# A change to a kernel

A Trainium2 kernel in raw Bass. Each change is traced through the code before it is run; then its result is given, and at the end why.

## The inputs

From the reference program:

~~~python
D_MODEL = 1024
BATCH = 1
SEQ = 256
DEPTH = 2
DEC_BATCH = 8
DEC_SEQ = 1
PAST_LEN = 2048
PAGE_SIZE = 128
D_CONV = D_MODEL // 2
CONV_W = 3
RET_HEADS = 4
RET_DK = 128
RET_DV = 128
D_RET = RET_HEADS * RET_DK
RET_CHUNK = 128
ROPE_BASE = 10000.0
D_FF = 3584
N_EXPERTS = 8
TOP_K = 2
D_EXPERT = 3584
D_PLE = 256
EPS = 1e-6
N_IN = 3 * D_CONV + 4 * D_RET + 2 * D_MODEL
N_DENSE = (DEPTH + 1) // 2
N_MOE = DEPTH // 2
kernel_name = "hybrid_conv_retention_moe_decoder_step"
_drawn_inputs = setup_inputs
def setup_inputs(seed: int = 0) -> dict:
    key = jax.random.key(seed)
    ks = jax.random.split(key, 32)
    f32 = jnp.float32
    nrm = lambda k, shape, scale: jax.random.normal(k, shape, f32) * scale
    gain = lambda k, shape: 1.0 + 0.02 * jax.random.normal(k, shape, f32)
    return {
        "x_prompt": nrm(ks[0], (BATCH, SEQ, D_MODEL), 1.0),
        "x_sample": nrm(ks[1], (DEC_BATCH, DEC_SEQ, D_MODEL), 1.0),
        "state_conv": nrm(ks[2], (DEPTH, DEC_BATCH, CONV_W - 1, D_CONV), 1.0),
        "state_ret": nrm(ks[3], (DEPTH, DEC_BATCH, RET_HEADS, RET_DK, RET_DV), 0.1),
        "p_prompt": nrm(ks[4], (DEPTH, BATCH, SEQ, D_PLE), 1.0),
        "p_sample": nrm(ks[5], (DEPTH, DEC_BATCH, DEC_SEQ, D_PLE), 1.0),
        "norm_mix_g": gain(ks[6], (DEPTH, D_MODEL)),
        "w_in": nrm(ks[7], (DEPTH, D_MODEL, N_IN), D_MODEL ** -0.5),
        "conv_w": nrm(ks[8], (DEPTH, CONV_W, D_CONV), CONV_W ** -0.5),
        "w_conv_out": nrm(ks[9], (DEPTH, D_CONV, D_MODEL), D_CONV ** -0.5),
        "w_ret_out": nrm(ks[10], (DEPTH, RET_HEADS * RET_DV, D_MODEL), (RET_HEADS * RET_DV) ** -0.5),
        "w_o": nrm(ks[11], (DEPTH, D_MODEL, D_MODEL), D_MODEL ** -0.5),
        "norm_ffn_g": gain(ks[12], (DEPTH, D_MODEL)),
        "w_dense_gu": nrm(ks[13], (N_DENSE, D_MODEL, 2 * D_FF), D_MODEL ** -0.5),
        "w_dense_down": nrm(ks[14], (N_DENSE, D_FF, D_MODEL), D_FF ** -0.5),
        "w_router": nrm(ks[15], (N_MOE, D_MODEL, N_EXPERTS), D_MODEL ** -0.5),
        "w_exp_gu": nrm(ks[16], (N_MOE, N_EXPERTS, D_MODEL, 2 * D_EXPERT), D_MODEL ** -0.5),
        "w_exp_down": nrm(ks[17], (N_MOE, N_EXPERTS, D_EXPERT, D_MODEL), D_EXPERT ** -0.5),
        "norm_ple_g": gain(ks[18], (DEPTH, D_MODEL)),
        "w_ple": nrm(ks[19], (DEPTH, D_PLE, D_MODEL), D_PLE ** -0.5),
        "w_ple_gate": nrm(ks[20], (DEPTH, D_MODEL, D_MODEL), D_MODEL ** -0.5),
        "norm_final_g": gain(ks[21], (D_MODEL,)),
    }
def setup_inputs(seed=0):
    import zlib
    import numpy as np
    out = dict(_drawn_inputs(seed))
    spreads = {}
    factors = {'norm_ple_g': 5.186, 'norm_final_g': 2.73}
    for name, (base, spread) in spreads.items():
        noise = np.random.default_rng([zlib.crc32(name.encode()), seed]).standard_normal(out[name].shape)
        drawn = base * np.exp(spread * noise) if base else spread * noise
        out[name] = __import__('jax').numpy.asarray(drawn.astype(out[name].dtype))
    for name, factor in factors.items():
        out[name] = (out[name] * factor).astype(out[name].dtype)
    return out
~~~

## The kernel

This version passes the check below. Parts that the changes do not touch are left out, as marked.

~~~python
import numpy as np
import concourse.bass as bass
from concourse import mybir
from contextlib import ExitStack
D = 1024
SEQ = 256
NB = 8
T = SEQ + NB
KT = D // 128
DC = 512
NH = 4
DK = 128
DR = NH * DK
DFF = 3584
NE = 8
DEPTH = 2
CW = 3
EPS = 1e-6
PAST = 2048
TT = 88
# ... lines 21 to 23 left out
RING = 3
LINE = 128
C_ID, C_ONE, C_CENT = 0, 128, 256
# ... lines 27 to 29 left out
C_EYE24 = C_KD + NH * 2
C_M1, C_M2 = C_EYE24 + 8, C_EYE24 + 9
C_IOTA = C_EYE24 + 10
C_TRI = C_IOTA + 128
# ... lines 34 to 39 stand in the diff
    c[:, C_ID:C_ID + 128] = np.eye(128)
    c[:, C_ONE:C_ONE + 128] = 1.0
    c[:, C_CENT:C_CENT + 128] = np.eye(128) - 1.0 / DK
    half = DK // 2
    inv = (10000.0 ** (-np.arange(half) / half)).astype(np.float32)
    pos = np.concatenate([np.arange(SEQ), np.full(NB, PAST)]).astype(np.float32)
    ang = (pos[None, :] * inv[:, None]).astype(np.float32).astype(np.float64)
    c[:half, C_COS:C_COS + T] = np.cos(ang)
    c[half:, C_COS:C_COS + T] = np.cos(ang)
    c[:half, C_SIN:C_SIN + T] = np.sin(ang)
    c[half:, C_SIN:C_SIN + T] = -np.sin(ang)
    m = np.arange(128)[:, None]
    l = np.arange(SEQ)[None, :]
    s = DK ** -0.5
    for h in range(NH):
        lg = float(np.log(np.float32(GAMMA[h])))
        d = np.where(l >= m, np.exp(np.maximum(l - m, 0) * lg), 0.0) * s
        c[:, C_DEC + h * SEQ:C_DEC + (h + 1) * SEQ] = d
        for i in range(2):
            c[:, C_KD + 2 * h + i] = np.exp((SEQ - 1 - 128 * i - m[:, 0]) * lg) * s
    c[:24, C_EYE24:C_EYE24 + 8] = np.tile(np.eye(8), (3, 1))
    c[8:16, C_M1] = 1.0
    c[16:24, C_M2] = s
    c[:, C_IOTA:C_IOTA + 128] = np.arange(128)[None, :]
    t = np.arange(TT)
    c[:TT, C_TRI:C_TRI + TT] = (t[:, None] < t[None, :])
    c[:, C_SLOT] = 3 * TT + 1 + np.arange(128)
    c[:TT, C_ROW:C_ROW + 3] = t[:, None] + TT * np.arange(3)[None, :] + 1
    return c
def chunk_bases():
    b, at = [], 0
# ... lines 71 to 81 left out
MOE_TURNS = MOE_CHUNKS // RAW
# ... lines 83 to 89 stand in the diff
        if l == 0:
            rows += [("gu0", 28), ("down0", 8), ("gu1", 28), ("down1", 8)]
        for name, n in rows + [("pw", 8), ("pg", 8)]:
            s[name] = at
# ... lines 94 to 96 left out
TB = tile_bases()
# ... lines 98 to 100 left out
def program(nc, A, O):
# ... lines 102 to 105 left out
    with es:
        def sb(name, shape, dt=F32):
            return es.enter_context(nc.sbuf_tensor(name, shape, dt))
        def sem(name):
            return es.enter_context(nc.semaphore(name))
        raw = sb("raw", [128, RAW, CH])
        whi = sb("whi", [128, CAST, CH], F32R)
        wlo = sb("wlo", [128, CAST, CH], F32R)
        x = sb("x", [128, KT, T])
        xh = sb("xh", [128, KT * T], F32R)
# ... lines 116 to 123 stand in the diff
        us = sb("us", [128, 4, NB])
        cbt = sb("cbt", [128, 4, 18])
        rstd = sb("rstd", [128, T])
        sq = sb("sq", [128, T])
# ... lines 128 to 132 left out
        scr = nc.alloc_sbuf_tensor_at("scr", [128, 20 * T], F32, offset=fr_at + 8 * T * 4)
# ... lines 134 to 138 left out
        PS = es.enter_context(nc.psum_tensor("PS", [128, 8, 512], F32))
        ident = con[:, C_ID:C_ID + 128]
# ... lines 141 to 155 left out
        xht = xh[:, :].rearrange("p (t c) -> p t c", c=T)
# ... lines 157 to 159 left out
        pgt = pg_[:, :].rearrange("p (t c) -> p t c", c=T)
# ... lines 161 to 170 stand in the diff
        ktok, vtok = scr[:, 0:256], scr[:, 256:512]
        sc = scr[:, 512:896]
        vd = fr[0:24, 8 * T + 896:8 * T + 1920].rearrange("p (b e) -> p b e", b=8)
        kraw = scr[0:24, 896:1024]
        kst = fr[0:24, 8 * T + 1920:8 * T + 2048]
        kst128 = fr[:, 8 * T + 1920:8 * T + 2048]
        vd128 = fr[:, 8 * T + 896:8 * T + 1920].rearrange("p (b e) -> p b e", b=8)
# ... lines 178 to 184 stand in the diff
        FIN_BANK = ((3, 4), (5, 6), (7, 0))
        LAST_BANK = (5, 6, 2, 3, 4, 5, 6, 2)
        PG_BANK = (0, 1, 2, 4, 5, 6, 1, 2)
        PW1 = TB[1]["pw"]
# ... lines 189 to 206 left out
        yrow = nc.dram_tensor("expert_rows", (NROW, D), F32, kind="Internal").ap()
        ys = z[:, 4096 + z_skip:4096 + z_skip + D]
        gh, gl = xh[:, 64:64 + D], xl[:, 64:64 + D]
        yh, yl = xh[:, 64 + D:64 + 2 * D], xl[:, 64 + D:64 + 2 * D]
# ... lines 211 to 217 stand in the diff
        vst = wr2[0:24, :]
        lgT = z[0:NE, 2400:2400 + T]
        posm = sb("posm", [TT, 3, ITEMS + 1])
# ... lines 221 to 223 left out
        gidx = sb("gidx", [128, 1], U32)
        sidx = sb("sidx", [128, 1], U32)
        gone = sb("gone", [128, 1])
# ... lines 227 to 235 stand in the diff
        x_ready, xh_ready, xl_ready = sem("x_ready"), sem("xh_ready"), sem("xl_ready")
        pool_chain, dve_chain = sem("pool_chain"), sem("dve_chain")
        sq_ready, stat_ready, root_ready, rstd_ready = (sem("sq_ready"), sem("stat_ready"),
# ... lines 239 to 246 stand in the diff
            sem("score_ready"), sem("sc_ready"), sem("so_ready"), sem("so_sent"))
        kv_outer, s_new = sem("kv_outer"), sem("s_new")
        s_in = [sem("s_in0"), sem("s_in1")]
        s_sent = [sem("s_sent0"), sem("s_sent1")]
# ... lines 251 to 287 left out
        epsb = sb("epsb", [128, 1])
        sgate = sb("sgate", [128, 1])
        eps_done, pprod = sem("eps_done"), sem("pprod")
        raw_half, half_hi = sem("raw_half"), sem("half_hi")
        in_x2, warm_ready, sum_done = sem("in_x2"), sem("warm_ready"), sem("sum_done")
        sqr_done, xg_done = sem("sqr_done"), sem("xg_done")
        SQR = {0: 0, 3: 8, 5: 16, 6: 24}
        scrt = scr[:, :].rearrange("p (t c) -> p t c", c=T)
        def sq_tile(norm, j):
            return (pgt if norm in (0, 5) else scrt)[:, j, :]
# ... lines 298 to 302 left out
        def x_at(norm, j):
            if norm == 5:
# ... lines 305 to 311 stand in the diff
        IN_BANK.update({PG0 + 3 + i: 4 + i for i in range(4)})
        IN_BANK.update({PG0 + 7: PG0 % RING, IN1: 4, IN1 + 1: 5, IN1 + 4: 6, IN1 + 5: 7})
        IN_BANK.update({TB[l]["o"] + i: 4 + i for l in range(DEPTH) for i in range(2)})
# ... lines 315 to 362 left out
        def _(sp):
            def load(c, src, turns=0, width=CH):
                if not (isinstance(turns, int) and c + RAW * turns < RAW):
                    sp.wait_ge(lo_done, (turns - 1) * RAW + c + 1)
# ... lines 367 to 380 stand in the diff
                b = CB[l]
# ... lines 382 to 395 stand in the diff
                        load(b["in"] + i, win[:, :, 256 * i:256 * i + 256])
# ... lines 397 to 404 left out
                for i in range(8):
                    at = 3 * DC + 4 * DR + 256 * i
# ... lines 407 to 411 left out
                if l == 0:
                    gu = rows(A["w_dense_gu"][0], 8)
                    dn = A["w_dense_down"][0].rearrange("(k p) n -> p k n", p=128)
                    for hf in range(2):
# ... lines 416 to 418 left out
                        with sp.Fori(0, 2) as it:
                            for s in range(6):
                                at = (s % 2) * DFF + 1792 * hf + 256 * (1 + s // 2)
# ... lines 422 to 450 left out
        def _(pool):
            n_chain = [0]
# ... lines 453 to 471 left out
            def sums(norm):
                tiles = {0: 4, 6: 6}.get(norm, KT)
                for j in range(1, tiles):
# ... lines 475 to 479 left out
                    if j == tiles - 1:
                        ins.then_inc(sq_ready, 1)
# ... lines 482 to 510 stand in the diff
                if l > 0:
                    pool.wait_ge(y_conv, l)
                    pool.wait_ge(cbt_ready, l)
                pool.tensor_tensor(ub[:, :, 2:2 + SEQ], CCt[:, :, 0:SEQ], CHt[:, :, 0:SEQ], ALU.mult).then_inc(u_ready, 1)
# ... lines 515 to 521 stand in the diff
                pool.tensor_copy(new[:, :, :, 0], old[:, :, :, 1]).then_inc(pad_done, 1)
# ... lines 523 to 528 stand in the diff
                pool.wait_ge(tile_taken, t["in"] + 24)
# ... lines 530 to 549 stand in the diff
                pool.tensor_tensor(Qt, Qt, Gt, ALU.mult).then_inc(og_ready, 1)
                pool.wait_ge(a_gated, 8 * (l + 1))
                for j in range(KT):
                    pool.wait_ge(tile_taken, t["ret"] + j + 1)
# ... lines 554 to 558 left out
            pool.memset(sq[:, :], 0.0).then_inc(zero_done, 1)
            pool.wait_ge(zero_done, 1)
            for c in range(4):
                pool.dma_start(yrow.rearrange("(p a) f -> p a f", p=98)[:, :, 256 * c:256 * c + 256],
                               sq[0:98, 0:256].unsqueeze(1).to_broadcast([98, 4, 256])).then_inc(yrow_out, 16)
# ... lines 564 to 591 left out
            pool.nop().then_inc(row_go, 1)
            for i in range(3):
                pool.dma_start(hsum[:, i, :], yrow[TT * i:TT * i + TT, :]).then_inc(acc_in, 16)
# ... lines 595 to 601 stand in the diff
        def dense_act(act, cast, root, split_x):
            b, t = CB[0], TB[0]
            def pair(q, c, tile, turns=0):
                gb = ffn_tiles(q)[0]
                cast(c + AHEAD, turns)
                act.wait_ge(tile_taken, tile + 2 + 12 * turns)
                nc.scalar.activation(gb, gb, ACT.Silu).then_inc(f_silu, 1)
                cast(c + 1 + AHEAD, turns)
            def hi(q, pos, turns=0):
                act.wait_ge(f_act, 1 + q + 3 * turns)
                dst = frt[:, ds(turns * 6 + 2 * pos, 2), :]
                nc.scalar.activation(dst, ffn_tiles(q)[2], ACT.Copy).then_inc(f_hi, 1)
# ... lines 614 to 634 left out
        def ple_act(act, cast, root, split_x, square, l, turns=0):
# ... lines 636 to 798 left out
        def _(act):
            def cast(c, turns=0):
# ... lines 801 to 803 left out
                nc.scalar.activation(whi[:, c % CAST, :], raw[:, c % RAW, :], ACT.Copy).then_inc(hi_done, 1)
            def split_x(norm, tiles=range(KT)):
                for j in tiles:
                    act.wait_ge(*x_at(norm, j))
                    nc.scalar.activation((ph2t if norm == 2 else xht)[:, j, :], x[:, j, :], ACT.Copy,
                                         scale=vec[:, GAIN[norm] + j:GAIN[norm] + j + 1]).then_inc(xh_ready, 1)
# ... lines 810 to 812 left out
            def root(norm):
                k = turn_of(norm)
                act.wait_ge(stat_ready, k + 1)
                if k > 0:
# ... lines 817 to 833 stand in the diff
            nc.scalar.activation(whi[:, 0, 1024:CH], raw[:, 0, 1024:CH], ACT.Copy).then_inc(hi_done, 1)
            split_x(0, range(4, 8))
# ... lines 836 to 841 stand in the diff
                if l == 0:
# ... lines 843 to 845 left out
                for i in range(1, 14):
# ... lines 847 to 861 stand in the diff
                        g = gate_tile(n)
                        nc.scalar.activation(g, g, ACT.Sigmoid).then_inc(gsig, 1)
                for s in range(SLOTS):
                    if s < NH:
# ... lines 866 to 872 left out
                        nc.scalar.activation(kst, PS[0:24, 3, 256:384], ACT.Copy, scale=m1).then_inc(ktok_ready, 1)
                        nc.scalar.activation(kraw, PS[0:24, 3, 256:384], ACT.Copy).then_inc(kraw_ready, 1)
# ... lines 875 to 889 left out
                    if s == 0:
                        act.wait_ge(tile_taken, t["conv"])
                    if s < 2:
                        for j in range(4 * s, 4 * s + 4):
                            p = t["conv"] + j
                            act.wait_ge(tile_ready, p + 1)
                            nc.scalar.activation(zt[:, j, :], PS[:, p % RING, 0:T], ACT.Copy).then_inc(tile_taken, 1)
# ... lines 897 to 900 left out
                    if s == 8:
                        act.wait_ge(r32, l + 1)
                        nc.scalar.activation(fr[:, 0:4 * T], Qt, ACT.Copy).then_inc(r_hi, 1)
                sigmoids(9)
# ... lines 905 to 911 stand in the diff
                def take_pw(j):
                    p = t["pw"] + j
                    act.wait_ge(tile_ready, p + 1)
                    nc.scalar.activation(zt[:, 20 + j, :], PS[:, pw_bank(p), 0:T], ACT.Copy).then_inc(tile_taken, 1)
# ... lines 916 to 918 left out
                        m_round(j)
# ... lines 920 to 926 stand in the diff
                split_x(NORM_OF["ffn", l], (7,))
                if l == 0:
                    dense_act(act, cast, root, split_x)
                    act.wait_ge(tile_taken, t["pw"])
# ... lines 931 to 994 left out
        def ple_dve(dve, v, cast, recip, take, split_x, l, turns=0):
# ... lines 996 to 1040 left out
        def moe_dve(dve, v, cast, recip, take, split_x, link, n_chain, newton):
# ... lines 1042 to 1172 left out
            def group(g, m, it=None, back=None, first=False, second=False, ahead=None, fetch=None, tail=False,
                      rows=True, part=None):
# ... lines 1175 to 1216 left out
            def item(it, back, fetch):
                rows = fetch is not None
# ... lines 1219 to 1260 left out
        def _(dve):
            v = nc.vector
            n_chain = [0]
            def link(ins):
                n_chain[0] += 1
                ins.then_inc(dve_chain, 1)
                dve.wait_ge(dve_chain, n_chain[0])
            def cast(c, turns=0):
                dve.wait_ge(hi_done, RAW * turns + c + 1)
                v.tensor_tensor(wlo[:, c % CAST, :], raw[:, c % RAW, :],
                                whi[:, c % CAST, :].bitcast(F32), ALU.subtract).then_inc(lo_done, 1)
            def split_x(n8, norm, j):
                dve.wait_ge(xh_ready, n8 + j + 1)
                hi, lo = (ph2t, pl2t) if norm == 2 else (xht, xlt)
                v.scalar_tensor_tensor(lo[:, j, :], x[:, j, :], vec[:, GAIN[norm] + j:GAIN[norm] + j + 1],
                                       hi[:, j, :].bitcast(F32), ALU.mult, ALU.subtract).then_inc(xl_ready, 1)
            def newton(y, ms, last=None):
# ... lines 1278 to 1283 left out
            def recip(norm):
                k = turn_of(norm)
                dve.wait_ge(root_ready, k + 1)
                v.tensor_scalar(nwt[:, :], PS[:, 3, 0:T], 1.0 / D, EPS, ALU.mult, ALU.add).then_inc(ms_ready, 1)
# ... lines 1288 to 1291 left out
            def take(p, dst, in1, op=ALU.mult, turns12=0):
                dve.wait_ge(tile_ready, p + 1 + turns12)
# ... lines 1294 to 1315 stand in the diff
            for j in range(4, 7):
# ... lines 1317 to 1321 left out
            for l in range(DEPTH):
                b, t = CB[l], TB[l]
                mixn = NORM_OF["in", l]
                def w_in(i):
# ... lines 1326 to 1331 left out
                    for s in range(2):
# ... lines 1333 to 1339 stand in the diff
                    if half == 0:
                        v.tensor_tensor(rtmp[0:64], X[64:128], tab(sin, 64), ALU.mult).then_inc(dve_chain, 1)
                        n_chain[0] += 1
# ... lines 1343 to 1348 left out
                def conv(tap):
# ... lines 1350 to 1382 left out
                for s in range(SLOTS):
                    if 1 <= s < NH + 1:
                        r = 4 * l + s - 1
                        def state(hf):
# ... lines 1387 to 1771 left out
        def _(pe):
            mm = nc.tensor.matmul
            def ready(c, turns=0):
                pe.wait_ge(lo_done, RAW * turns + c + 1)
            def free(p, turns12=0):
                if p in FREE_AFTER:
                    if FREE_AFTER[p] is not None:
                        pe.wait_ge(tile_taken, FREE_AFTER[p])
                elif p >= RING:
                    pe.wait_ge(tile_taken, p - RING + 1 + turns12)
                return PS[:, in_bank(p), 0:T]
# ... lines 1783 to 1788 left out
            def chunk(c, p, nk, nt, ah, al, turns=0, turns12=0, each=None, norm=None, at_tile=0, at_k=None):
                ready(c, turns)
                W = nt * 128
                for n in range(nt):
                    out = free(p + n, turns12)
                    for k in range(nk):
                        if each is not None and n == 0:
                            pe.wait_ge(each[0], each[1][k])
                        at = k * W + n * 128
# ... lines 1798 to 1803 left out
            def chunk_late(c, p, each, norm, ah, al):
                ready(c)
                outs = [free(p), free(p + 1)]
                def some(n, ks):
                    for k in ks:
                        if n == 0:
                            pe.wait_ge(each[0], each[1][k])
                        at = k * 256 + n * 128
# ... lines 1812 to 1820 left out
            def two_late(c, p, each, norm):
                outs = [free(p + n) for n in range(4)]
                def some(n, ks, begins=False):
                    cc, h = c + n // 2, n % 2
                    for k in ks:
                        if n == 0:
                            pe.wait_ge(each[0], each[1][k])
                        at = k * 256 + h * 128
# ... lines 1829 to 1842 left out
            def tiles_hi(c, p, ks, ns, begins=True):
                for k in ks:
                    for n in ns:
                        at = 256 * k + 128 * n
# ... lines 1847 to 1851 left out
            def tile_lo(c, p, n, begins=False):
                for k in range(KT):
                    at = 256 * k + 128 * n
# ... lines 1855 to 1858 left out
                ins.then_inc(tile_ready, 1)
            def first_in():
                p = TB[0]["in"]
                free(p)
                free(p + 1)
                for hf, cast_done in enumerate((half_hi, hi_done)):
# ... lines 1865 to 1871 stand in the diff
                                         x_part[:, k, :], start=done is xh_ready and k == 0, stop=False)
                                if done is xh_ready and k == 0 and n == 0:
# ... lines 1874 to 1882 left out
                tile_lo(1, p + 2, 0, begins=True)
# ... lines 1884 to 1889 stand in the diff
                p = TB[0]["in"] + 2 * i
                ready(i)
                for n in range(2):
                    if i in (3, 4) and 2 * i + n < 9:
                        pe.wait_ge(tile_taken, TB[0]["in"] + 2 * i + n - 5)
                    elif i > 2:
                        pe.wait_ge(tile_taken, p + n - RING + 1)
                    for k in range(KT):
                        at = 256 * k + 128 * n
# ... lines 1899 to 1901 left out
                    ins.then_inc(tile_ready, 1)
            def stat(norm):
                pe.wait_ge(sq_ready, norm + 1)
                if norm > 0:
                    pe.wait_ge(ms_ready, turn_of(norm))
# ... lines 1907 to 1932 stand in the diff
                if l == 0:
# ... lines 1934 to 1958 stand in the diff
                for s in range(SLOTS):
                    if s > 0 and s <= NH:
                        h, r = s - 1, 4 * l + s - 1
# ... lines 1962 to 1969 stand in the diff
                        def outer(hf):
                            mm(PS[:, 7, :].rearrange("p (b e) -> p b e", b=4), kst128, vd128[:, 4 * hf:4 * hf + 4, :],
# ... lines 1972 to 2051 left out
            def final(k):
                if k in (0, 4):
                    pe.wait_ge(tile_taken, TB[1]["pg"] + (6 if k else 5))
# ... lines 2055 to 2064 left out
            pe.wait_ge(tile_taken, TB[1]["pg"] + 7)
            for i, at in enumerate(FIN_AT):
# ... lines 2067 to 2090 stand in the diff
~~~

## The check

Each version is built for the chip and then run in the instruction-level simulator with its race detector on. The run must end, and the outputs must be finite and agree with the reference within bounds. A version can fail by a data race, a semaphore race, a deadlock, NaN or inf, wrong values, a read of memory that it has not written, or a refusal by the build. The simulator fills memory that was never written with NaN and refuses most reads of bytes that still belong to an earlier tile.

## Change 1, to the kernel above

~~~diff
--- before.py
+++ after.py
@@ -34,6 +34,7 @@
 C_ROW = C_TRI + TT
 C_SLOT = C_ROW + 3
 NCONST = C_SLOT + 1
+NSMALL = 80 + DEPTH * 64 + 64
 GAMMA = [1.0 - 2.0 ** (-5.0 - h) for h in range(NH)]
 def constants():
     c = np.zeros((128, NCONST), np.float32)
@@ -83,7 +84,7 @@
 SLOTS = 10
 ITEMS = 3 * NE
 def tile_bases():
-    b, at = [], 10
+    b, at = [], 1
     for l in range(DEPTH):
         s = {}
         rows = [("in", 28), ("conv", 8), ("gate", 16), ("ret", 8), ("o", 8)]
@@ -116,8 +117,10 @@
         xl = sb("xl", [128, KT * T], F32R)
         con = sb("con", [128, NCONST])
         idr = sb("idr", [128, 128], F32R)
-        vec = sb("vec", [128, 80])
-        cst = sb("cst", [128, DEPTH, 4, 16])
+        small = sb("small", [128, NSMALL])
+        vec = small[:, 0:80]
+        cst = small[:, 80:208].rearrange("p (l k c) -> p l k c", l=DEPTH, k=4)
+        wrr = small[:, 208:272]
         ph = sb("ph", [128, 4, T], F32R)
         pl = sb("pl", [128, 4, T], F32R)
         ub = sb("ub", [128, 4, 2 + SEQ])
@@ -161,10 +164,7 @@
         def pg_tile(l, j):
             return pgt[:, j, :] if l == 0 else zt[:, 8 + j, :]
         xtok = z[:, 0:3 * D].rearrange("p (t f) -> p t f", t=3)
-        ptok = scr[0:TT, 0:3 * 512].rearrange("p (t f) -> p t f", t=3)
-        vrow = z[0:56, 4608:4736]
-        wrow = z[0:24, 5760:5888]
-        crow = z[0:16, 4736:4736 + 1024].rearrange("p (l f) -> p l f", l=DEPTH)
+        praw = scr[:, 0:4 * T].rearrange("p (k t) -> p k t", k=4)
         CBt, CCt, CHt = zt[:, 0:4, :], zt[:, 4:8, :], zt[:, 8:12, :]
         Qt, Kt, Vt, Gt = zt[:, 12:16, :], zt[:, 16:20, :], zt[:, 20:24, :], zt[:, 24:28, :]
         rtmp = scr[:, 0:4 * T].rearrange("p (h t) -> p h t", h=4)
@@ -178,7 +178,6 @@
         kv128 = fr[:, 8 * T + 896:8 * T + 2048]
         St = [scr[:, 2112 + 1024 * i:3136 + 1024 * i] for i in range(2)]
         so = scr[:, 4160:4672].rearrange("p (h e) -> p h e", h=4)
-        cout = scr[0:18, 4672:5184]
         diag = scr[0:TT, 1056:2112].rearrange("p (n c) -> p n c", c=TT)
         frs = sb("frs", [128, 3, 3])
         FIN_AT = (0, 128, T - 128)
@@ -211,7 +210,6 @@
         sel = ph[0:TT, 0:2, :].rearrange("p a t -> p (a t)")[:, 0:384].rearrange("p (i s) -> p i s", i=3)
         selT = pl[:, 0, :]
         sgm, aam = z[:, z_skip:z_skip + 512], z[:, z_skip + 512:z_skip + 1024]
-        wrr = sb("wrr", [128, 64])
         rt = z[0:TT, 1600:2200]
         wr2 = sb("wr2", [128, 128], F32R)
         wrh, wrl = wr2[:, 0:64], wr2[:, 64:128]
@@ -227,9 +225,8 @@
         idx = nc.alloc_sbuf_tensor_at("idx", [TT, 3, 8], U32, offset=z_at + 1904 * 4)
         raw_landed = [sem(f"raw_landed{i}") for i in range(RAW)]
         hi_done, lo_done, chunk_begun = sem("hi_done"), sem("lo_done"), sem("chunk_begun")
-        in_con, in_id, in_x, in_wr = sem("in_con"), sem("in_id"), sem("in_x"), sem("in_wr")
-        in_vec, in_crow, in_p, p_ready, p_lo = (sem("in_vec"), sem("in_crow"), sem("in_p"),
-                                                sem("p_ready"), sem("p_lo"))
+        in_con, in_id, in_x = sem("in_con"), sem("in_id"), sem("in_x")
+        in_small, in_p, p_lo = sem("in_small"), sem("in_p"), sem("p_lo")
         tile_ready, tile_taken = sem("tile_ready"), sem("tile_taken")
         idr_done, pad_done = sem("idr_done"), sem("pad_done")
         p_hi = sem("p_hi")
@@ -239,8 +236,7 @@
                                                         sem("root_ready"), sem("rstd_ready"))
         u_ready, y_conv, a32, a_hi, a_lo = (sem("u_ready"), sem("y_conv"), sem("a32"), sem("a_hi"),
                                             sem("a_lo"))
-        cbt_ready, cbT_ready, cout_ready, cout_sent = (sem("cbt_ready"), sem("cbT_ready"),
-                                                       sem("cout_ready"), sem("cout_sent"))
+        cbt_ready, cout_sent = sem("cbt_ready"), sem("cout_sent")
         rope_ready, bank3_ready, vT_ready, ktok_ready, vtok_ready = (
             sem("rope_ready"), sem("bank3_ready"), sem("vT_ready"), sem("ktok_ready"), sem("vtok_ready"))
         score_ready, sc_ready, so_ready, so_sent = (
@@ -305,7 +301,9 @@
                 return moe_done, j + 1
             if norm in (3, 6):
                 return x_ready, 8 * (norm // 3 - 1) + j + 1
-            base = {0: 1, 1: TB[0]["o"], 2: TB[0]["down1"], 4: TB[1]["o"]}[norm]
+            if norm == 0:
+                return (in_x if j < 4 else in_x2), 16
+            base = {1: TB[0]["o"], 2: TB[0]["down1"], 4: TB[1]["o"]}[norm]
             return tile_taken, base + j + 1
         IN_BANK = {TB[0]["in"] + 3: 4, TB[0]["in"] + 4: 5, TB[0]["in"] + 5: 6}
         PG0, IN1 = TB[0]["pg"], TB[1]["in"]
@@ -367,14 +365,6 @@
                 k = src.shape[1] if len(src.shape) == 3 else 1
                 dst = raw[:, c % RAW, 0:width].rearrange("p (k n) -> p k n", k=k)
                 sp.dma_start(dst, src).then_inc(raw_landed[c % RAW], 16)
-            sp.dma_start(con[:, 0:256], A["constants"][:, 0:256]).then_inc(in_id, 16)
-            xp = A["x_prompt"].rearrange("b t f -> (b t) f")
-            xs = A["x_sample"].rearrange("b t f -> (b t) f")
-            sp.dma_start(xtok[0:NB, 2, :], xs).then_inc(in_x, 16)
-            sp.dma_start(xtok[:, 0:2, 0:512], xp.rearrange("(i p) f -> p i f", p=128)[:, :, 0:512]).then_inc(in_x, 16)
-            sp.dma_start(xtok[:, 0:2, 512:1024],
-                         xp.rearrange("(i p) f -> p i f", p=128)[:, :, 512:1024]).then_inc(in_x2, 16)
-            sp.wait_ge(in_id, 16)
             def rows(w, nk):
                 return w.rearrange("(k p) n -> p k n", p=128)[:, 0:nk, :]
             for l in range(DEPTH):
@@ -382,14 +372,16 @@
                 win = rows(A["w_in"][l], 8)
                 if l == 0:
                     for i in range(14):
-                        if i == 1:
-                            sp.wait_ge(in_x2, 16)
                         if 2 <= i < RAW:
                             sp.wait_ge(raw_landed[i - 2], 16)
+                        if i == 2:
+                            sp.dma_start(con[:, 0:256], A["constants"][:, 0:256]).then_inc(in_id, 16)
                         if i == 4:
                             sp.dma_start(con[:, 256:], A["constants"][:, 256:]).then_inc(in_con, 16)
                         if i == 0:
                             for hf, landed in enumerate((raw_half, raw_landed[0])):
+                                sp.dma_start(x[:, 4 * hf:4 * hf + 4, :],
+                                             A["x_tiles"][:, 4 * hf:4 * hf + 4, :]).then_inc((in_x, in_x2)[hf], 16)
                                 sp.dma_start(raw[:, 0, 1024 * hf:1024 * hf + 1024].rearrange("p (k n) -> p k n", k=4),
                                              win[:, 4 * hf:4 * hf + 4, 0:256]).then_inc(landed, 16)
                             continue
@@ -482,29 +474,21 @@
                         pool.wait_ge(sq_ready, norm + 1)
                     else:
                         link(ins)
-            pp = A["p_prompt"].rearrange("l b t f -> (b t) l f")
-            ps_ = A["p_sample"].rearrange("l b t f -> (b t) l f")
             pool.memset(ub[:, :, 0:2], 0.0).then_inc(pad_done, 1)
             pool.wait_ge(pad_done, 1)
             sums(0)
-            for i in range(2):
-                pool.dma_start(ptok[:, i, :].rearrange("p (l f) -> p l f", l=2), pp[TT * i:TT * i + TT]).then_inc(in_p, 16)
-            pool.dma_start(ptok[0:80, 2, :].rearrange("p (l f) -> p l f", l=2), pp[2 * TT:SEQ]).then_inc(in_p, 16)
-            pool.dma_start(ptok[80:88, 2, :].rearrange("p (l f) -> p l f", l=2), ps_).then_inc(in_p, 16)
-            pool.dma_start(wrr[:, :].rearrange("p (k n) -> p k n", n=NE), A["w_router"][0].rearrange("(k p) n -> p k n", p=128)).then_inc(in_wr, 16)
+            pool.dma_start(praw, A["p_tiles"]).then_inc(in_p, 16)
             for l in range(DEPTH):
                 t = TB[l]
                 if l > 0:
                     pool.wait_ge(chunk_begun, CB[l]["in"] + 1)
                     pool.wait_ge(so_sent, 16 * l)
-                    pool.wait_ge(cout_sent, 32 * l)
                 def load_state(h):
                     r = 4 * l + h
                     if r >= 2:
                         pool.wait_ge(s_sent[r % 2], 16 * (r // 2))
                         pool.wait_ge(bank3_ready, 6 * l + h + 1 if h >= 2 else 6 * l - 6 + h + 5)
-                    pool.dma_start(St[r % 2].rearrange("p (b e) -> p b e", b=8),
-                                   A["state_ret"][l, :, h, :, :].rearrange("b d e -> d b e")).then_inc(s_in[r % 2], 16)
+                    pool.dma_start(St[r % 2], A["state_tiles"][l, h]).then_inc(s_in[r % 2], 16)
                 load_state(0)
                 load_state(1)
                 pool.wait_ge(tile_taken, t["in"] + 12)
@@ -515,7 +499,7 @@
                 pool.tensor_tensor(us[:, :, :], CCt[:, :, SEQ:T], CHt[:, :, SEQ:T], ALU.mult).then_inc(u_ready, 1)
                 pool.wait_ge(u_ready, 2 * l + 2)
                 if l > 0:
-                    pool.wait_ge(cbT_ready, l)
+                    pool.wait_ge(cout_sent, 16 * l)
                 new = cbt[:, :, 2:18].rearrange("p k (b w) -> p k b w", w=2)
                 old = cst[:, l, :, :].rearrange("p k (b w) -> p k b w", w=2)
                 pool.tensor_copy(cbt[:, :, 0:2], ub[:, :, SEQ:SEQ + 2]).then_inc(pad_done, 1)
@@ -523,6 +507,7 @@
                 pool.tensor_copy(new[:, :, :, 1], us[:, :, :]).then_inc(pad_done, 1)
                 pool.wait_ge(pad_done, 1 + 3 * (l + 1))
                 pool.nop().then_inc(cbt_ready, 1)
+                pool.dma_start(O["conv_tiles"][l], cbt[:, :, :]).then_inc(cout_sent, 16)
                 pool.wait_ge(y_conv, l + 1)
                 pool.tensor_tensor(CHt, CBt, CCt, ALU.mult).then_inc(a32, 1)
                 pool.wait_ge(rope_ready, 2 * l + 2)
@@ -530,20 +515,16 @@
                 for n, X in enumerate((Kt, Vt)):
                     pool.tensor_copy(sq[:, 96 * n:96 * n + 96].rearrange("p (h c b) -> p h c b", h=NH, c=3),
                                      X[:, :, SEQ:T].unsqueeze(2).to_broadcast([128, NH, 3, NB])).then_inc(kv_rows, 1)
-                pool.wait_ge(p_ready, 1)
+                pool.wait_ge(p_lo, 1)
                 pool.memset(kv128.bitcast(F32), 0.0).then_inc(kv_zero, 1)
-                pool.wait_ge(cout_ready, l + 1)
-                pool.dma_start(O["conv_prompt"][l, 0, :, :], cout[0:2, :]).then_inc(cout_sent, 16)
-                pool.dma_start(O["conv_sample"][l].rearrange("b w c -> (b w) c"), cout[2:18, :]).then_inc(cout_sent, 16)
                 for h in range(NH):
                     r = 4 * l + h
                     pool.wait_ge(s_new, 2 * r + 2)
-                    pool.dma_start(O["ret_sample"][l, :, h, :, :].rearrange("b d e -> d b e"),
-                                   St[r % 2].rearrange("p (b e) -> p b e", b=8)).then_inc(s_sent[r % 2], 16)
+                    pool.dma_start(O["state_tiles"][l, h], St[r % 2]).then_inc(s_sent[r % 2], 16)
                     if h + 2 < NH:
                         load_state(h + 2)
                 pool.wait_ge(so_ready, 4 * l + 4)
-                pool.dma_start(O["ret_prompt"][l, 0, :, :, :].rearrange("h d e -> d h e"), so).then_inc(so_sent, 16)
+                pool.dma_start(O["ret_tiles"][l], so).then_inc(so_sent, 16)
                 pool.wait_ge(oc_ready, l + 1)
                 pool.tensor_tensor(rtmp, Qt, Qt, ALU.mult).then_inc(osq_ready, 1)
                 pool.wait_ge(gsilu_ready, l + 1)
@@ -595,7 +576,7 @@
                 pool.wait_ge(acc_in, 16 * i + 16)
             sums(5)
             sums(6)
-            pool.wait_ge(cout_sent, 32 * DEPTH)
+            pool.wait_ge(cout_sent, 16 * DEPTH)
             pool.wait_ge(so_sent, 16 * DEPTH)
             for i in range(2):
                 pool.wait_ge(s_sent[i], 16 * 2 * DEPTH)
@@ -817,17 +798,11 @@
                     act.wait_ge(rstd_ready, k)
                 nc.scalar.activation(sq_root[:, :], PS[:, 3, 0:T], ACT.Sqrt, bias=epsb[:, :],
                                      scale=1.0 / D).then_inc(root_ready, 1)
-            act.dma_start(vrow[0:16, :], A["norm_mix_g"].rearrange("l (k p) -> (l k) p", p=128)).then_inc(in_vec, 16)
-            act.dma_start(vrow[16:32, :], A["norm_ffn_g"].rearrange("l (k p) -> (l k) p", p=128)).then_inc(in_vec, 16)
-            act.dma_start(vrow[32:48, :], A["norm_ple_g"].rearrange("l (k p) -> (l k) p", p=128)).then_inc(in_vec, 16)
-            act.dma_start(vrow[48:56, :], A["norm_final_g"].rearrange("(k p) -> k p", p=128)).then_inc(in_vec, 16)
-            act.dma_start(wrow, A["conv_w"].rearrange("l w (k p) -> (l w k) p", p=128)).then_inc(in_crow, 16)
-            act.dma_start(crow, A["state_conv"].rearrange("l b w c -> (b w) l c")).then_inc(in_crow, 16)
-            act.wait_ge(in_id, 16)
-            nc.scalar.activation(idr[:, :], ident, ACT.Copy).then_inc(idr_done, 1)
+            act.dma_start(small[:, :], A["small_tiles"]).then_inc(in_small, 16)
             act.wait_ge(eps_done, 1)
-            act.wait_ge(tile_taken, 1)
-            split_x(0, range(0, 4))
+            nc.scalar.activation(sgate[:, :], epsb[:, :], ACT.Copy)
+            act.wait_ge(in_small, 16)
+            split_x(0, range(0, 3))
             act.wait_ge(raw_half, 16)
             nc.scalar.activation(whi[:, 0, 0:1024], raw[:, 0, 0:1024], ACT.Copy).then_inc(half_hi, 1)
             act.wait_ge(raw_landed[0], 16)
@@ -836,6 +811,8 @@
             cast(1)
             for j in range(KT):
                 square(0, j)
+            act.wait_ge(in_id, 16)
+            nc.scalar.activation(idr[:, :], ident, ACT.Copy).then_inc(idr_done, 1)
             for l in range(DEPTH):
                 b, t = CB[l], TB[l]
                 mixn = NORM_OF["in", l]
@@ -847,15 +824,12 @@
                     if l > 0 or i > 1:
                         cast(b["in"] + i + AHEAD)
                     if l == 0 and i == 5:
-                        act.wait_ge(p_ready, 1)
-                        nc.scalar.activation(ph[:, :, :], PS[:, 4:8, 0:T], ACT.Copy).then_inc(p_hi, 1)
+                        act.wait_ge(in_p, 16)
+                        nc.scalar.activation(ph[:, :, :], praw, ACT.Copy).then_inc(p_hi, 1)
                 act.wait_ge(a32, l + 1)
                 nc.scalar.activation(fr[:, 0:4 * T], CHt, ACT.Copy).then_inc(a_hi, 1)
-                act.wait_ge(cbT_ready, l + 1)
                 if l > 0:
-                    act.wait_ge(cout_sent, 32 * l)
                     act.wait_ge(so_sent, 16 * l)
-                nc.scalar.activation(cout, PS[0:18, 7, 0:512], ACT.Copy).then_inc(cout_ready, 1)
                 def sigmoids(s):
                     for n in (2 * s - 4, 2 * s - 3):
                         act.wait_ge(tile_taken, t["gate"] + n + 1)
@@ -905,7 +879,6 @@
                 for i in range(2):
                     act.wait_ge(s_sent[i], 32 * (l + 1))
                 act.wait_ge(so_sent, 16 * (l + 1))
-                act.wait_ge(cout_sent, 32 * (l + 1))
                 def m_round(j):
                     act.wait_ge(m32, 8 * l + j + 1)
                     nc.scalar.activation(frt[:, 8 + j, :], zt[:, j, :], ACT.Copy).then_inc(m_hi, 1)
@@ -920,7 +893,6 @@
                 for i in range(4):
                     cast(b["o"] + i + AHEAD)
                     if l == 1 and i == 0:
-                        act.wait_ge(in_wr, 16)
                         act.wait_ge(vtok_ready, 16)
                         nc.scalar.activation(wrh[:, :], wrr[:, :], ACT.Copy).then_inc(wr_hi, 1)
                     split_x(NORM_OF["ffn", l], range(max(2 * i - 1, 0), 2 * i + 1))
@@ -1294,22 +1266,16 @@
                 v.tensor_tensor(dst, PS[:, in_bank(p), 0:T], in1, op).then_inc(tile_taken, 1)
             v.memset(sq[:, :], 0.0).then_inc(warm_ready, 1)
             v.memset(epsb[:, :], EPS).then_inc(eps_done, 1)
-            dve.wait_ge(tile_ready, 1)
-            v.tensor_copy(vec[:, 0:56], PS[:, 0, 0:56]).then_inc(tile_taken, 1)
-            def first_split(j):
-                dve.wait_ge(tile_taken, 2 + j)
+            dve.nop().then_inc(tile_taken, 1)
+            dve.wait_ge(in_small, 16)
+            dve.wait_ge(in_x, 16)
+            v.tensor_scalar(xht[:, 3, :], x[:, 3, :], vec[:, 3:4], None, ALU.mult).then_inc(xh_ready, 1)
+            dve.wait_ge(xh_ready, 4)
+            for j in range(4):
                 split_x(0, 0, j)
-            for j in range(KT):
-                dve.wait_ge(tile_ready, 2 + j)
-                v.tensor_copy(x[:, j, :], PS[:, (1 + j) % RING, 0:T]).then_inc(tile_taken, 1)
-                if j > 3:
-                    first_split(j - 4)
+            dve.wait_ge(in_x2, 16)
             for j in range(4, KT):
-                first_split(j)
-            dve.wait_ge(tile_ready, 10)
-            v.tensor_copy(vec[:, 56:80], PS[:, 9 % RING, 128:152]).then_inc(dve_chain, 1)
-            n_chain[0] += 1
-            v.tensor_copy(cst[:, :, :, :].rearrange("p l k c -> p (l k c)"), PS[:, 9 % RING, 0:128]).then_inc(tile_taken, 1)
+                split_x(0, 0, j)
             dve.wait_ge(half_hi, 1)
             cast(0)
             cast(1)
@@ -1333,7 +1299,7 @@
                         take(t["in"] + 2 * i + s, zt[:, 2 * i + s, :], rstd[:, :])
                     if l == 0 and i == 5:
                         dve.wait_ge(p_hi, 1)
-                        v.tensor_tensor(pl[:, :, :], PS[:, 4:8, 0:T], ph[:, :, :].bitcast(F32), ALU.subtract).then_inc(p_lo, 1)
+                        v.tensor_tensor(pl[:, :, :], praw, ph[:, :, :].bitcast(F32), ALU.subtract).then_inc(p_lo, 1)
                 def rope(X, half, n):
                     def tab(a, lo):
                         return a[lo:lo + 64, :].unsqueeze(1).to_broadcast([64, 4, T])
@@ -1865,7 +1831,7 @@
                     pe.wait_ge(cast_done, 1)
                     for x_part, done in ((xht, xh_ready), (xlt, xl_ready)):
                         for k in range(4 * hf, 4 * hf + 4):
-                            pe.wait_ge(done, k + 1)
+                            pe.wait_ge(done, 4 if done is xh_ready and k < 4 else k + 1)
                             for n in range(2):
                                 ins = mm(PS[:, in_bank(p + n), 0:T],
                                          whi[:, 0, 256 * k + 128 * n:256 * k + 128 * n + 128],
@@ -1884,6 +1850,7 @@
                 tile_lo(1, p + 2, 1)
                 pe.wait_ge(sq_ready, 1)
                 pe.wait_ge(sum_done, 3)
+                pe.wait_ge(in_id, 16)
                 mm(PS[:, 3, 0:T], ones, sacc[:, :], start=True, stop=False)
                 mm(PS[:, 3, 0:T], ones, nwt[:, :], start=False, stop=True).then_inc(stat_ready, 1)
             def in_chunk(i):
@@ -1907,26 +1874,7 @@
                 mm(PS[:, 3, 0:T], ones, sacc[:, :], start=True, stop=True).then_inc(stat_ready, 1)
             pe.wait_ge(warm_ready, 1)
             for i in range(6):
-                mm(PS[:, 7, 0:T], sq[:, 0:128], sq[:, :], start=True, stop=True)
-            pe.wait_ge(in_id, 16)
-            pe.wait_ge(in_vec, 64)
-            nc.tensor.transpose(PS[:, 0, 0:56], vrow, con[0:56, C_ID:C_ID + 56]).then_inc(tile_ready, 1)
-            pe.wait_ge(in_x, 32)
-            for j in range(KT):
-                if j == 4:
-                    pe.wait_ge(in_x2, 16)
-                out = free(1 + j)
-                for i in range(2):
-                    nc.tensor.transpose(out[:, 128 * i:128 * i + 128], xtok[:, i, 128 * j:128 * j + 128], ident)
-                nc.tensor.transpose(out[:, SEQ:T], xtok[0:NB, 2, 128 * j:128 * j + 128],
-                                    con[0:NB, C_ID:C_ID + NB]).then_inc(tile_ready, 1)
-            pe.wait_ge(in_crow, 32)
-            free(9)
-            nc.tensor.transpose(PS[:, 9 % RING, 128:152], wrow, con[0:24, C_ID:C_ID + 24])
-            for l in range(DEPTH):
-                for k in range(4):
-                    ins = nc.tensor.transpose(PS[:, 9 % RING, (4 * l + k) * 16:(4 * l + k) * 16 + 16],
-                                              crow[:, l, 128 * k:128 * k + 128], con[0:16, C_ID:C_ID + 16])
+                ins = mm(PS[:, 7, 0:T], sq[:, 0:128], sq[:, :], start=True, stop=True)
             ins.then_inc(tile_ready, 1)
             for l in range(DEPTH):
                 b, t = CB[l], TB[l]
@@ -1934,25 +1882,12 @@
                     first_in()
                     for i in range(2, 14):
                         in_chunk(i)
-                        if i == 4:
-                            pe.wait_ge(in_p, 64)
-                            pe.wait_ge(tile_taken, t["in"] + 6)
-                            for j in range(4):
-                                for k in range(3):
-                                    ins = nc.tensor.transpose(PS[:, 4 + j, TT * k:TT * k + TT],
-                                                              ptok[:, k, 128 * j:128 * j + 128],
-                                                              con[0:TT, C_ID:C_ID + TT])
-                            ins.then_inc(p_ready, 1)
                 else:
                     two_late(b["in"], t["in"], x_split(24), 3)
                     for i in range(2, 14):
                         chunk(b["in"] + i, t["in"] + 2 * i, 8, 2, xht, xlt)
                 pe.wait_ge(ms_ready, turn_of(NORM_OF["in", l]) + 1)
-                pe.wait_ge(cbt_ready, l + 1)
                 pe.wait_ge(p_lo, 1)
-                for k in range(4):
-                    ins = nc.tensor.transpose(PS[0:18, 7, 128 * k:128 * k + 128], cbt[:, k, :], ident)
-                ins.then_inc(cbT_ready, 1)
                 pe.wait_ge(rope_ready, 2 * l + 2)
                 pe.wait_ge(kv_rows, 2 * l + 2)
                 pe.wait_ge(tile_taken, t["in"] + 24)
@@ -1962,8 +1897,6 @@
                         pe.wait_ge(ktok_ready, 3 * r + 3)
                         pe.wait_ge(kst_ready, r + 1)
                         pe.wait_ge(vtok_ready, 2 * r + 2)
-                        if h == 0:
-                            pe.wait_ge(cout_ready, l + 1)
                         if r > 0:
                             pe.wait_ge(s_new, 2 * r)
                             pe.wait_ge(o_taken, r)
@@ -2067,24 +2000,44 @@
                 for n, part in enumerate((nwt, sq_tile(6, 7))):
                     ins = mm(PS[:, 1, i:i + 1], part[:, at:at + 128], ones[:, 0:1], start=n == 0, stop=n == 1)
             ins.then_inc(stat_ready, 1)
-_INS = ["x_prompt", "x_sample", "state_conv", "state_ret", "p_prompt", "p_sample", "norm_mix_g", "w_in",
-        "conv_w", "w_conv_out", "w_ret_out", "w_o", "norm_ffn_g", "w_dense_gu", "w_dense_down",
-        "w_router", "w_exp_gu", "w_exp_down", "norm_ple_g", "w_ple", "w_ple_gate", "norm_final_g"]
-_OUTS = [("y_prompt", (1, SEQ, D)), ("y_sample", (NB, 1, D)), ("conv_prompt", (DEPTH, 1, CW - 1, DC)),
-         ("ret_prompt", (DEPTH, 1, NH, DK, DK)), ("conv_sample", (DEPTH, NB, CW - 1, DC)),
-         ("ret_sample", (DEPTH, NB, NH, DK, DK))]
+_WEIGHTS = ["w_in", "w_conv_out", "w_ret_out", "w_o", "w_dense_gu", "w_dense_down", "w_exp_gu", "w_exp_down",
+            "w_ple", "w_ple_gate"]
+_OUTS = [("y_prompt", (1, SEQ, D)), ("y_sample", (NB, 1, D)), ("conv_tiles", (DEPTH, 128, 4, 18)),
+         ("ret_tiles", (DEPTH, 128, NH, DK)), ("state_tiles", (DEPTH, NH, 128, NB * DK))]
+def tiles_of(rows):
+    return np.ascontiguousarray(np.swapaxes(rows, -1, -2).reshape(*rows.shape[:-2], -1, 128, rows.shape[-2]))
+def laid_out(inputs):
+    given = {name: np.ascontiguousarray(inputs[name]) for name in _WEIGHTS}
+    xs = np.concatenate([inputs["x_prompt"][0], inputs["x_sample"][:, 0]])
+    given["x_tiles"] = np.ascontiguousarray(tiles_of(xs).transpose(1, 0, 2))
+    ps = np.concatenate([inputs["p_prompt"][:, 0], inputs["p_sample"][:, :, 0]], axis=1)
+    given["p_tiles"] = np.ascontiguousarray(tiles_of(ps).reshape(4, 128, T).transpose(1, 0, 2))
+    gains = [inputs["norm_mix_g"], inputs["norm_ffn_g"], inputs["norm_ple_g"], inputs["norm_final_g"], inputs["conv_w"]]
+    vecs = np.concatenate([np.asarray(g).reshape(-1, 128) for g in gains])
+    convs = tiles_of(np.asarray(inputs["state_conv"]).reshape(DEPTH, 2 * NB, DC)).transpose(2, 0, 1, 3).reshape(128, -1)
+    router = np.asarray(inputs["w_router"])[0].reshape(KT, 128, NE).transpose(1, 0, 2).reshape(128, -1)
+    given["small_tiles"] = np.ascontiguousarray(np.concatenate([vecs.T, convs, router], axis=1))
+    state = np.asarray(inputs["state_ret"]).transpose(0, 2, 3, 1, 4)
+    given["state_tiles"] = np.ascontiguousarray(state.reshape(DEPTH, NH, DK, NB * DK))
+    given["constants"] = constants()
+    return given
 def kernel(**inputs):
     import concourse.bacc as bacc
     from concourse.bass_utils import run_bass_kernel_spmd
     nc = bacc.Bacc("TRN2", target_bir_lowering=False, num_devices=1)
     arrays, A, O = {}, {}, {}
-    given = {name: np.ascontiguousarray(inputs[name]) for name in _INS}
-    given["constants"] = constants()
-    for name, a in given.items():
+    for name, a in laid_out(inputs).items():
         arrays[f"in_{name}"] = a
         A[name] = nc.dram_tensor(f"in_{name}", a.shape, mybir.dt.from_np(a.dtype), kind="ExternalInput").ap()
     for name, shape in _OUTS:
         O[name] = nc.dram_tensor(f"out_{name}", shape, mybir.dt.float32, kind="ExternalOutput").ap()
     program(nc, A, O)
     r = run_bass_kernel_spmd(nc, [arrays], core_ids=[0])
-    return tuple(r.results[0][f"out_{name}"] for name, _ in _OUTS)
+    out = {name: r.results[0][f"out_{name}"] for name, _ in _OUTS}
+    conv = out["conv_tiles"].reshape(DEPTH, 128, 4, 18)
+    conv_prompt = conv[..., 0:2].transpose(0, 3, 2, 1).reshape(DEPTH, 1, CW - 1, DC)
+    conv_sample = conv[..., 2:].reshape(DEPTH, 128, 4, NB, 2).transpose(0, 3, 4, 2, 1).reshape(DEPTH, NB, CW - 1, DC)
+    ret_prompt = out["ret_tiles"].reshape(DEPTH, DK, NH, DK).transpose(0, 2, 1, 3).reshape(DEPTH, 1, NH, DK, DK)
+    ret_sample = out["state_tiles"].reshape(DEPTH, NH, DK, NB, DK).transpose(0, 3, 1, 2, 4)
+    return tuple(np.ascontiguousarray(a) for a in (out["y_prompt"], out["y_sample"], conv_prompt, ret_prompt,
+                                                   conv_sample, ret_sample))
~~~

### Trace

1. Inventory, in diff order.
- `NSMALL = 80 + DEPTH * 64 + 64` = 272. `tile_bases` starts at 1 instead of 10.
- `vec`, `cst`, `wrr` become slices of `small`. `praw` replaces `ptok` at the start of `scr`; `vrow`, `wrow`, `crow`, `cout` go.
- Semaphores `in_wr, in_vec, in_crow, p_ready, cbT_ready, cout_ready` go; `in_small` comes.
- `x_at(0, j)` gives `in_x` or `in_x2`, 16.
- SP: `x` is loaded directly in two halves; constants 0:256 load at `i == 2`.
- Pool: one `p_tiles` DMA, plain state DMAs, and `cbt` sent straight out with `cout_sent` 16 per layer.
- ACT: one small DMA, a copy into `sgate`, `split_x(0, range(0, 3))`, `idr` later, `ph` from `praw`.
- DVE: a nop increments `tile_taken`; tile 3 of `xht` is written by DVE and increments `xh_ready`.
- PE: waits 4 on `xh_ready` for k < 4; the transposes go, and the last warm-up matmul increments `tile_ready`.
- Host: new layouts and inverse layouts.

2. Layout of `small`. The gains give 16+16+16+8 = 56 rows and `conv_w` gives 2*3*4 = 24, so 80 columns in the old order. State: (2,16,512) becomes (2,4,128,16), then (128,2,4,16) = 128 columns. Router: 8*8 = 64. The slices 0:80, 80:208 and 208:272 match.

3. Other layouts. `x_tiles` is (8,128,264) transposed to (128,8,264), matching `x`. `p_tiles` is (128,4,264), with index 2*l+k as before. `state_tiles` has b then e in the free dimension, matching the old `(b e)` split. Conv output columns 0:2 are the prompt and 2: are (b w); the inverse transposes restore these orders.

4. Tile numbering. The base shift is 9, a multiple of `RING` = 3, so p % 3 is kept: `in+0` was 10 % 3 = 1 and is 1 % 3 = 1. Counts: one warm-up `tile_ready` and one nop `tile_taken` make 1 each before tile 1. Tile 3 uses bank 0, with `free(3)` asking for `tile_taken` >= 1; no tile now occupied bank 0 before it. At i = 3, n = 0, p = 7 is in bank 1 and waits for `in + 1` = 2, which is the take of tile 1. The numbering agrees. `FREE_AFTER` is not printed.

5. Does removing the p transposes leave `praw` exposed? It occupies `scr` elements 0..1055; `St` starts at 2112. Pool's DMA increments `in_p`, ACT waits 16 and writes `ph`, DVE waits `p_hi` 1 and writes `pl`. `rtmp` overlaps `praw`, and DVE writes it in `rope`; the exact call is left out. Pool's later work waits for `p_lo` 1 and PE also waits for it. The printed order holds.

6. Does `cbt` survive its DMA? Layer 0: `pool.wait_ge(pad_done, 4)` precedes the DMA. Layer 1 waits `cout_sent` 16 before the first `cbt` write. The final wait is 32. Bank 7 loses its transposes together with `cbT_ready` and `cout_ready`, so no `cout` copy remains to be protected.

7. Constants. `ones` is first read by the statistic matmuls, and `pe.wait_ge(in_id, 16)` now stands before them. ACT waits `in_id` before `idr`. `cst` is read by Pool after `tile_taken` has reached `in + 12`, and those takes follow DVE's `in_small` wait. The warm-up reads `sq` after `warm_ready`.

8. New DVE operand: `v.tensor_scalar(xht[:, 3, :], x[:, 3, :], vec[:, 3:4], None, ALU.mult)`. One SBUF input, a [128,1] scalar and an F32R output, the kind of output DVE already writes in `wlo`. It waits for both `in_small` and `in_x`. The operand closes; its increment remains.

9. Who increments `xh_ready` in the first norm? ACT: A0, A1, A2, then A4..A7. DVE: D3. ACT's order is `split_x(0, range(0, 3))`, wait `raw_half`, first half of `whi`, wait `raw_landed[0]`, second half, `split_x(0, range(4, 8))`. Between A2 and A4 it waits on `raw_half`, `raw_landed[0]` and `x_at(0, 4)` = (`in_x2`, 16). All are DMA semaphores; none follows D3.

10. Can a wait for 4 be met by two different sets? PE asks `pe.wait_ge(done, 4 if done is xh_ready and k < 4 else k + 1)`. The intended set is {A0, A1, A2, D3}. If DVE is late, {A0, A1, A2, A4} also gives 4, and PE may read `xht[:, 3, :]` before D3 writes it. Does any earlier PE wait include D3? `half_hi` comes from ACT, before A4, with no DVE dependency on tile 3. `xl_ready`, which follows D3 on DVE, is waited only after the hi matmuls of k 0..3. Nothing closes this first wait.

11. The same ambiguity on DVE: `dve.wait_ge(xh_ready, 4)` is meant to cover D3's own completion before `split_x(0, 0, 3)` reads `xht[:, 3, :]`. With A4 arriving first, the wait passes while D3 may be in flight. The Trainium skill's Vector engine page says that the pipeline drain does not make a same-engine read after write safe without a semaphore, so queue order does not rescue it.

12. Does likely timing remove it? D3 needs one instruction after the loads, while ACT does three splits and two half casts before A4, so D3 normally lands first. That is timing, not order. Elsewhere a counter changes hands with a wait: `act.wait_ge(tile_taken, t["conv"])` stands before ACT takes over `tile_taken` from DVE. No such wait precedes A4. Waits for 5 to 7 are likewise ambiguous in isolation, although for PE the intervening `xl_ready` waits come after D3.

13. Weighing. Layouts, numbering and buffer reuse hold on the printed lines. The one open place is `xh_ready`, incremented by two engines with A4 unordered against D3, while the wait for 4 must mean D3. Values would probably be right in the simulated timing, so the forecast is that the detector reports a semaphore race at the first projection, ahead of any data fault.

Verdict before the run: it fails with a semaphore race (chance of passing: 30 in 100).

### Result

The version failed with a semaphore race.

~~~text
SemaphoreRace: Activation (I-1378) increments semaphore 121:xh_ready from 4 to 5 and is not ordered after DVE (I-2969)'s wait for it >= 4, which can be met by DVE (I-2967) (incremented it to 2) and also by this update: on hardware the wait may pass after either.
~~~

## Trying a fix

Step 11 found this fault: I-1378 is Activation's tile 4 split (4 to 5), and I-2967 is DVE's tile 3 write, here to 2. One `act.wait_ge(xh_ready, 4)` before tile 4 also mends step 10's PE wait and the later counts.

~~~diff
--- before.py
+++ after.py
@@ -808,4 +808,5 @@
             act.wait_ge(raw_landed[0], 16)
             nc.scalar.activation(whi[:, 0, 1024:CH], raw[:, 0, 1024:CH], ACT.Copy).then_inc(hi_done, 1)
+            act.wait_ge(xh_ready, 4)
             split_x(0, range(4, 8))
             cast(1)
~~~

Before ACT's tile 4 only its three splits and DVE's one can make 4, so every later increment follows all the increments that the waits for 4 count. DVE's write needs only `in_small` and `in_x`, so no cycle arises, and no count changes. The remaining risk is a second fault behind this one, where removed handshakes such as `cbT_ready` or `cout_ready` ordered left-out code; the printed uses look closed. Chance of passing: 83 in 100.

The patched version passed the check.

The pass confirms that the report is gone and no second fault showed in the simulator; the patched version was not run on a chip. The patch cures the fault for both the DVE wait and the PE wait. It gives up one overlap: ACT cannot start tile 4 before DVE's write of tile 3 completes. The forecast's risk in left-out code was a guess, and the pass shows no such fault.

## Why change 1 failed

The rule, from the message and the settled ordering of counts: an increment that can meet a wait in place of a counted one must be ordered after that wait, or after the increments that it counts. Before the change ACT alone incremented `xh_ready` in the first norm, in queue order.

A chip could be harmed: PE's own wait for 4 could pass before tile 3 is written, by the code's ordering (not run). The DVE read is less exposed, because three splits stand between the write and it.

The trace in hindsight. Steps 9 to 11 hold and decide the case.

Step 11 overreaches in "so queue order does not rescue it". After the wait, `split_x` for j = 0, 1, 2 runs before tile 3 is read, and the Trainium skill's Vector engine page reports that one intervening DVE op removed the measured stale read. The semaphore race stands all the same.

Step 13 places the report "at the first projection"; the message names DVE's wait, in the first norm's split. PE's wait, step 10, carries the real chip risk.

Step 12's guess that D3 lands early agrees with the message. Steps 4 and 5 leaned on left-out lines (`FREE_AFTER`, the `rope` call); the patched version's pass supports them in the simulator.

To carry over. When one tile of a counted series moves to another engine, list who can make up each awaited count, and check that every increment outside the intended set is ordered after the wait or after the increments that it counts; if not, make the engine that continues the series wait for the moved tile, or give that tile its own semaphore.
